# A change to a kernel

A Trainium2 kernel in Tile for eight cores. Each change is traced through the code before it is run; then its result is given, and at the end why.

## The inputs

From the reference program:

~~~python
D_MODEL = 1024
BATCH = 1
SEQ = 256
DEPTH = 1
GDN_HEADS = 4
GDN_DK = 128
GDN_DV = 128
HG_HEADS = 4
HG_DK = 128
HG_DV = 128
GDN_QK = GDN_HEADS * GDN_DK
GDN_V = GDN_HEADS * GDN_DV
HG_K = HG_HEADS * HG_DK
HG_V = HG_HEADS * HG_DV
D_MIX = GDN_V + HG_V
D_IN = 2 * GDN_QK + 2 * GDN_V + 2 * GDN_HEADS + 2 * HG_K + 2 * HG_V
CONV_K = 4
CHUNK = 64
N_EXPERTS = 64
N_GROUPS = 8
TOPK_GROUPS = 4
TOP_K = 8
D_EXPERT = 256
D_SHARED = 256
ROUTE_SCALE = 2.5
MOE_BLOCK = 128
EPS = 1e-6
kernel_name = "hybrid_gdn_hgrn2_moe_adaln"
_drawn_inputs = setup_float32
def setup_float32(seed: int = 0) -> dict:
    key = jax.random.key(0)
    ks = jax.random.split(key, 24)
    f32 = jnp.float32
    nrm = lambda k, s, sc: jax.random.normal(k, s, f32) * sc
    dt = jnp.exp(jax.random.uniform(ks[8], (DEPTH, GDN_HEADS), f32, np.log(1e-3), np.log(1e-1)))
    return {
        "x": nrm(ks[0], (BATCH, SEQ, D_MODEL), 1.0),
        "c": nrm(ks[1], (BATCH, D_MODEL), 1.0),
        "w_ada": nrm(ks[2], (DEPTH, D_MODEL, 6 * D_MODEL), 0.5 * D_MODEL ** -0.5),
        "b_ada": nrm(ks[3], (DEPTH, 6 * D_MODEL), 0.01),
        "norm1_w": 1.0 + nrm(ks[4], (DEPTH, D_MODEL), 0.02),
        "w_in": nrm(ks[5], (DEPTH, D_MODEL, D_IN), D_MODEL ** -0.5),
        "conv_w": nrm(ks[6], (DEPTH, CONV_K, 2 * GDN_QK + GDN_V), CONV_K ** -0.5),
        "gdn_a_log": jnp.log(jax.random.uniform(ks[7], (DEPTH, GDN_HEADS), f32, 1.0, 16.0)),
        "gdn_dt_bias": dt + jnp.log(-jnp.expm1(-dt)),
        "gdn_norm_w": 1.0 + nrm(ks[9], (DEPTH, GDN_DV), 0.02),
        "hg_lb": nrm(ks[10], (DEPTH + 1, HG_K), 0.1),
        "hg_norm_w": 1.0 + nrm(ks[11], (DEPTH, HG_V), 0.02),
        "w_out": nrm(ks[12], (DEPTH, D_MIX, D_MODEL), D_MIX ** -0.5),
        "norm2_w": 1.0 + nrm(ks[13], (DEPTH, D_MODEL), 0.02),
        "w_router": nrm(ks[14], (DEPTH, D_MODEL, N_EXPERTS), D_MODEL ** -0.5),
        "router_bias": nrm(ks[15], (DEPTH, N_EXPERTS), 0.01),
        "w_gate": nrm(ks[16], (DEPTH, N_EXPERTS, D_MODEL, D_EXPERT), D_MODEL ** -0.5),
        "w_up": nrm(ks[17], (DEPTH, N_EXPERTS, D_MODEL, D_EXPERT), D_MODEL ** -0.5),
        "w_down": nrm(ks[18], (DEPTH, N_EXPERTS, D_EXPERT, D_MODEL), D_EXPERT ** -0.5),
        "ws_gate": nrm(ks[19], (DEPTH, D_MODEL, D_SHARED), D_MODEL ** -0.5),
        "ws_up": nrm(ks[20], (DEPTH, D_MODEL, D_SHARED), D_MODEL ** -0.5),
        "ws_down": nrm(ks[21], (DEPTH, D_SHARED, D_MODEL), D_SHARED ** -0.5),
        "final_norm_w": 1.0 + nrm(ks[22], (D_MODEL,), 0.02),
    }
def setup_float32(seed=0):
    import zlib
    import numpy as np
    out = dict(_drawn_inputs(seed))
    spreads = {}
    factors = {'norm1_w': 3.298,
     'gdn_norm_w': 17.66,
     'hg_lb': 6.28,
     'hg_norm_w': 19.386,
     'final_norm_w': 7.884,
     'norm2_w': 7.533,
     'router_bias': 4.748}
    for name, (base, spread) in spreads.items():
        noise = np.random.default_rng([zlib.crc32(name.encode()), seed]).standard_normal(out[name].shape)
        drawn = base * np.exp(spread * noise) if base else spread * noise
        out[name] = __import__('jax').numpy.asarray(drawn.astype(out[name].dtype))
    for name, factor in factors.items():
        out[name] = (out[name] * factor).astype(out[name].dtype)
    return out
def setup_inputs():
    return {k: jnp.asarray(v).astype(jnp.bfloat16) for k, v in setup_float32(0).items()}
~~~

## The kernel

This version passes the check below. Parts that the changes do not touch are left out, as marked.

~~~python
from concourse import mybir
import concourse.bass as bass
A = ("core_a", "core_b", "hbm")
BF = mybir.dt.bfloat16
F32 = mybir.dt.float32
AF = mybir.ActivationFunctionType
OP = mybir.AluOpType
ET = mybir.EngineType
EPS = 1e-6
LNEXP = "natural_log_exp_and_others"
def input_shard_spec():
    return {
        "w_ada": (None, None, A),
        "w_gate": (None, A, None, None),
        "w_up": (None, A, None, None),
        "w_down": (None, A, None, None),
        "ws_gate": (None, None, A),
        "ws_up": (None, None, A),
        "ws_down": (None, A, None),
    }
def kernel(tc, ins, outs):
    nc = tc.nc
    V, S, G, T, SY = nc.vector, nc.scalar, nc.gpsimd, nc.tensor, nc.sync
    with tc.sbuf_pool(name="sb", bufs=1) as sb, tc.psum_pool(name="ps", bufs=8) as psp:
        def st(name, shape, dt=F32):
            return sb.tile(shape, dt, name=name)
        def bank(cols=512, dt=F32):
            return psp.tile([128, cols], dt, name="bk", tag="bk")
        def after(d, inst):
            tc.add_manual_dep(
                d.ins, inst.ins.name,
                mybir.DependencyInfo(mybir.DependencyClass.Sync, mybir.DependencyReason.DATA), reason="order")
            return d
# ... lines 34 to 38 left out
        h2_mine = st("h2_mine", [128, 8, 32], BF)
        h2_all = st("h2_all", [128, 8, 8, 32], BF)
        gt_mine = st("gt_mine", [64, 32], BF)
        gt_all = st("gt_all", [64, 8, 32], BF)
        mo_pay = st("mo_pay", [128, 8, 8, 32], BF)
        mo_rcv = st("mo_rcv", [128, 8, 256], BF)
        y_mine = st("y_mine", [128, 256], BF)
# ... lines 46 to 51 left out
        ) as cc:
# ... lines 53 to 55 left out
            def sm(name, shape, dt=F32):
                return mix.tile(shape, dt, name=name)
            early = early_cm.__enter__()
            def se(name, shape, dt=F32):
                return early.tile(shape, dt, name=name)
# ... lines 61 to 70 left out
            vecc = se("vecc", [8, 128], BF)
            vec = se("vec", [88, 128], BF)
            SY.dma_start(out=vecc[:], in_=ins["c"][0].rearrange("(k p) -> k p", p=128))
            wada = se("wada", [128, 8, 768], BF)
            wav = ins["w_ada"][0].rearrange("(k p) n -> p k n", p=128)
            for q in range(4):
                SY.dma_start(out=wada[:, 2 * q:2 * q + 2, :], in_=wav[:, 2 * q:2 * q + 2, :])
            x = se("x", [128, 2, 1024], BF)
            SY.dma_start(out=x[:], in_=ins["x"][0].rearrange("(t p) d -> p t d", p=128))
            S.dma_start(out=vec[24:72, :], in_=ins["b_ada"][0].rearrange("(k p) -> k p", p=128))
            S.dma_start(out=vec[0:8, :], in_=ins["norm1_w"][0].rearrange("(k p) -> k p", p=128))
            S.dma_start(out=vec[8:16, :], in_=ins["norm2_w"][0].rearrange("(k p) -> k p", p=128))
# ... lines 83 to 90 left out
            winv = ins["w_in"][0].rearrange("(k p) n -> p k n", p=128)
            wba = sm("wba", [128, 8, 8], BF)
            adt = st("adt", [128, 8], BF)
            xm = se("xm", [32, 1024], BF)
            wr = se("wr", [128, 8, 64], BF)
            rbias = st("rbias", [32, 64], BF)
            SY.dma_start(out=win[:, :, 1, :], in_=winv[:, :, bass.ds(woff + 512, 128)])
            wg, wu, wd = [], [], []
            last = []
            def load_expert(e, pool, gate=None):
                wg.append(pool.tile([128, 8, 256], BF, name=f"wg{e}"))
                wu.append(pool.tile([128, 8, 256], BF, name=f"wu{e}"))
                wd.append(pool.tile([128, 2, 1024], BF, name=f"wd{e}"))
                for dst, src in (
                    (wg[e], ins["w_gate"][0, e].rearrange("(k p) f -> p k f", p=128)),
                    (wu[e], ins["w_up"][0, e].rearrange("(k p) f -> p k f", p=128)),
                    (wd[e], ins["w_down"][0, e].rearrange("(j p) d -> p j d", p=128)),
                ):
                    d = SY.dma_start(out=dst[:], in_=src)
                    if len(last) >= 2:
                        after(d, last[-2])
                    if gate is not None:
                        after(d, gate)
                    last.append(d)
# ... lines 115 to 122 left out
            G.memset(ones2[:], 1.0)
            eps = st("eps", [128, 1])
            G.memset(eps[:], EPS)
            warm = sm("warm", [128, 512], BF)
            V.memset(warm[:], 1.0)
            def keep_warm(n):
                p = bank()
                for i in range(n):
                    T.matmul(p[:], warm[:, 0:128], warm[:], start=(i == 0), stop=(i == n - 1))
            masks = mixer_masks(nc, sm, ones, ones2, None, idf)
            keep_warm(6)
            pv = bank(1024, BF)
            vt = st("vt", [128, 96])
# ... lines 136 to 145 left out
            cab = st("cab", [128, 8, 2], BF)
            V.tensor_copy(out=cab[:, :, 0], in_=cs[:])
            V.tensor_tensor(cab[:, :, 1], cs[:], cab[:, :, 0], OP.subtract)
            pm = bank()
            first = True
            for k in range(8):
                for n in range(6):
# ... lines 153 to 166 left out
            after(SY.dma_start(out=xm[:], in_=ins["x"][0, bass.ds(pid * 32, 32), :]), modw)
            after(SY.dma_start(out=wr[:], in_=ins["w_router"][0].rearrange("(k p) n -> p k n", p=128)), modw)
            after(SY.dma_start(out=rbias[:], in_=ins["router_bias"][0:1, :].broadcast_to([32, 64])), modw)
            ssx = st("ssx", [128, 2])
            rsx = st("rsx", [128, 2])
            junk = se("junk", [128, 1024])
            for t in range(2):
                S.activation(out=junk[:], in_=x[:, t, :], func=AF.Square, accum_out=ssx[:, t:t + 1])
            S.activation(out=rsx[:], in_=ssx[:], func=AF.Ln, scale=1.0 / 1024, bias=eps[:])
            S.activation(out=rsx[:], in_=rsx[:], func=AF.Exp, scale=-0.5)
            prs = bank()
            for t in range(2):
                T.matmul(prs[:, t * 128:(t + 1) * 128], rsx[:, t:t + 1].broadcast_to([128, 128]), idf[:],
                         start=True, stop=True)
            rsb = st("rsb", [128, 256])
            S.activation(out=rsb[:], in_=prs[:, 0:256], func=AF.Copy)
            xrT = se("xrT", [128, 8, 256])
            h1T = sm("h1T", [128, 8, 2, 256], BF)
            for kk in range(2):
                pt = bank(1024, BF)
                for j in range(4):
                    for t in range(2):
                        T.transpose(pt[:, j * 256 + t * 128:j * 256 + t * 128 + 128],
                                    x[:, t, (kk * 4 + j) * 128:(kk * 4 + j + 1) * 128], idb[:])
                V.tensor_tensor(xrT[:, kk * 4:kk * 4 + 4, :], pt[:].rearrange("p (k t) -> p k t", k=4),
                                rsb[:].unsqueeze(1).broadcast_to([128, 4, 256]), OP.mult)
            pvb = bank(1024, BF)
            T.transpose(pvb[:, 0:88], vec[:], idb[0:88, 0:88])
# ... lines 195 to 199 left out
            AT = sm("AT", [128, 2, 128])
            G.memset(AT[:], 0.0)
            masks["AT"] = AT
            G.memset(o_pay[:], 0.0)
            cc.wait_inc(s_mod, inc, acquire=[mod_all[:]])
            modT = st("modT", [128, 48])
            modr = V.tensor_tensor(modT[:], mod_all[:].rearrange("p r f -> p (r f)"), baT, OP.add)
# ... lines 207 to 209 left out
            a2 = st("a2", [128, 8])
            V.scalar_tensor_tensor(a1[:], sc1, 1.0, n1T, OP.add, OP.mult)
            for k in range(8):
                S.activation(out=h1T[:, k, 0, :], in_=xrT[:, k, :], func=AF.Identity,
                             scale=a1[:, k:k + 1], bias=sh1[:, k:k + 1])
                V.tensor_scalar(xrT[:, k, :], xrT[:, k, :], a1[:, k:k + 1], sh1[:, k:k + 1], OP.mult, OP.add)
                (G if k in (2, 5) else V).tensor_tensor(h1T[:, k, 1, :], xrT[:, k, :], h1T[:, k, 0, :], OP.subtract)
            V.scalar_tensor_tensor(a2[:], sc2, 1.0, n2T, OP.add, OP.mult)
            wout = st("wout", [128, 8, 1024], BF)
            wov = ins["w_out"][0].rearrange("(k p) n -> p k n", p=128)
# ... lines 220 to 233 left out
                hsel[e_] = pids[e_] % 4
            esel = st("esel", [64, 8], BF)
            V.tensor_copy(out=esel[:], in_=idf[0:64, bass.ds(pids[ET.DVE] * 8, 8)])
            px = bank(1024, BF)
            for k in range(8):
                T.transpose(px[:, k * 32:(k + 1) * 32], xm[:, k * 128:(k + 1) * 128], idb[0:32, 0:32])
            xmT = st("xmT", [128, 256])
            wrf = st("wrf", [128, 8, 64])
            S.activation(out=xmT[:], in_=px[:, 0:256], func=AF.Copy)
            G.tensor_copy(out=wrf[:], in_=wr[:])
            early_cm.__exit__(None, None, None)
            for arm in tc.Switch(idx, 2):
                with tc.sbuf_pool(name=f"arm{arm}", bufs=1) as ap_:
                  sa_ = lambda name, shape, dt=F32: ap_.tile(shape, dt, name=name)
                  if arm == 0:
                    gdn(tc, nc, sa_, bank, win, wba, adt, h1T, cvT, gnT, masks, ones, idf, eps, o_pay, hsel)
                  else:
                    hg(tc, nc, sa_, bank, win, h1T, hnT, lbT, masks, ones, idf, eps, o_pay)
            mix_cm.__exit__(None, None, None)
            late_cm = tc.sbuf_pool(name="late", bufs=1, reuse_waits="tile")
            late = late_cm.__enter__()
            inc = cc.remote_dma_broadcast_einops(o_rcv[:], o_pay[:], remote_sem=s_o,
                                                 rearrange="R P S F -> S P R F")
            cc.wait_inc(s_o, inc, acquire=[o_rcv[:]])
            rB = st("rB", [128, 32])
            orcvd = V.tensor_tensor(rB[:], o_rcv[:, 4, 32:64], o_rcv[:, 5, 32:64], OP.add)
# ... lines 260 to 284 left out
            V.tensor_tensor(tmp[:], tmp[:], g1.unsqueeze(2).broadcast_to([128, 8, 32]), OP.mult)
            V.tensor_tensor(x1[:], tmp[:], xmT[:].rearrange("p (k i) -> p k i", k=8), OP.add)
            sq = st("sq", [128, 8, 32])
            V.tensor_tensor(sq[:], x1[:], x1[:], OP.mult)
            pq = bank()
            for k in range(8):
                T.matmul(pq[:, 0:32], ones[:], sq[:, k, :], start=(k == 0), stop=(k == 7))
            r2 = st("r2", [128, 32])
            S.activation(out=r2[:], in_=pq[:, 0:32], func=AF.Ln, scale=1.0 / 1024, bias=eps[:])
            S.activation(out=r2[:], in_=r2[:], func=AF.Exp, scale=-0.5)
            h2f = st("h2f", [128, 8, 32])
            V.tensor_tensor(h2f[:], x1[:], r2[:].unsqueeze(1).broadcast_to([128, 8, 32]), OP.mult)
            V.tensor_tensor(h2f[:], h2f[:], a2[:].unsqueeze(2).broadcast_to([128, 8, 32]), OP.mult)
            V.tensor_tensor(h2f[:], h2f[:], sh2.unsqueeze(2).broadcast_to([128, 8, 32]), OP.add)
            V.tensor_copy(out=h2_mine[:], in_=h2f[:])
            inc = cc.remote_dma_broadcast_einops(h2_all[:].rearrange("p r k i -> p r (k i)"),
                                                 h2_mine[:].rearrange("p k i -> p (k i)"),
                                                 remote_sem=s_h2, repeat="R p f -> S p R f")
            pr = bank()
            for k in range(8):
                T.matmul(pr[0:32, 0:64], h2f[:, k, :], wrf[:, k, :], start=(k == 0), stop=(k == 7))
            sc = st("sc", [32, 64])
            S.activation(out=sc[:], in_=pr[0:32, 0:64], func=AF.Exp, scale=-1.0)
            V.tensor_scalar_add(sc[:], sc[:], 1.0)
            V.reciprocal(sc[:], sc[:])
            sel = st("sel", [32, 8, 8])
# ... lines 311 to 336 left out
            inc2 = cc.remote_dma_broadcast_einops(gt_all[:], gt_mine[:], remote_sem=s_gt,
                                                  repeat="R p f -> S p R f")
            cc.wait_inc(s_h2, inc, acquire=[h2_all[:]])
            cc.wait_inc(s_gt, inc2, acquire=[gt_all[:]])
            for e in range(6, 8):
                load_expert(e, late)
            gtb = st("gtb", [128, 8, 8, 32], BF)
            for e2 in range(4):
                pg = bank()
                for j in range(2):
                    e = e2 * 2 + j
                    T.matmul(pg[:, j * 256:(j + 1) * 256], esel[:, e:e + 1].broadcast_to([64, 128]),
                             gt_all[:].rearrange("p r i -> p (r i)"), start=True, stop=True)
                S.activation(out=gtb[:, e2 * 2:e2 * 2 + 2].rearrange("p e r i -> p (e r i)"), in_=pg[:], func=AF.Copy)
            acc = [bank() for _ in range(4)]
            def accv(n):
                return acc[n // 2][:, (n % 2) * 256:(n % 2) * 256 + 256]
            pw = bank()
# ... lines 355 to 363 left out
                T.matmul(accv(n), wsd[:, n * 128:(n + 1) * 128], sa[:], start=(n % 2 == 0), stop=False,
                         skip_group_check=True)
            with tc.sbuf_pool(name="ex", bufs=3) as ex:
                for e in range(8):
                    ph, pu = bank(), bank()
                    for pp, w in ((ph, wg[e]), (pu, wu[e])):
                        for f in range(2):
                            for k in range(8):
                                T.matmul(pp[:, f * 256:(f + 1) * 256], w[:, k, f * 128:(f + 1) * 128],
                                         h2_all[:, :, k, :], start=(k == 0), stop=(k == 7))
                    sl = ex.tile([128, 2, 256], BF, name="sl")
                    S.activation(out=sl[:].rearrange("p f t -> p (f t)"), in_=ph[:], func=AF.Silu)
                    a_ = ex.tile([128, 2, 256], BF, name="a_")
                    V.tensor_tensor(a_[:].rearrange("p f t -> p (f t)"), sl[:].rearrange("p f t -> p (f t)"), pu[:], OP.mult)
                    b_ = ex.tile([128, 2, 256], BF, name="b_")
                    V.tensor_tensor(b_[:], a_[:], gtb[:, e].rearrange("p r i -> p (r i)").unsqueeze(1).broadcast_to([128, 2, 256]),
                                    OP.mult)
                    for n in range(8):
                        for f in range(2):
                            T.matmul(accv(n), wd[e][:, f, n * 128:(n + 1) * 128], b_[:, f, :], start=False,
                                     stop=(e == 7 and f == 1), skip_group_check=True)
            late_cm.__exit__(None, None, None)
            for q in range(4):
                src = acc[q][:].rearrange("p (k s i) -> p s k i", k=2, s=8)
                dst = mo_pay[:, :, 2 * q:2 * q + 2, :]
# ... lines 389 to 392 left out
            inc = cc.remote_dma_broadcast_einops(mo_rcv[:], mo_pay[:].rearrange("p s k i -> p s (k i)"),
                                                 remote_sem=s_mo, rearrange="R P S F -> S P R F")
            cc.wait_inc(s_mo, inc, acquire=[mo_rcv[:]])
            pf = bank()
            for r in range(8):
# ... lines 398 to 400 left out
                            g2.unsqueeze(2).broadcast_to([128, 8, 32]), OP.mult)
            V.tensor_tensor(x2[:], x2[:], x1[:], OP.add)
            sq2 = st("sq2", [128, 8, 32])
            V.tensor_tensor(sq2[:], x2[:], x2[:], OP.mult)
            pq2 = bank()
            for k in range(8):
                T.matmul(pq2[:, 0:32], ones[:], sq2[:, k, :], start=(k == 0), stop=(k == 7))
            r3 = st("r3", [128, 32])
            S.activation(out=r3[:], in_=pq2[:, 0:32], func=AF.Ln, scale=1.0 / 1024, bias=eps[:])
            S.activation(out=r3[:], in_=r3[:], func=AF.Exp, scale=-0.5)
            V.tensor_tensor(x2[:], x2[:], r3[:].unsqueeze(1).broadcast_to([128, 8, 32]), OP.mult)
            yT = st("yT", [128, 8, 32])
            V.tensor_tensor(yT[:], x2[:], fnT.unsqueeze(2).broadcast_to([128, 8, 32]), OP.mult)
            py = bank()
            for k in range(8):
                T.transpose(py[32 * (k // 2):32 * (k // 2) + 32, (k % 2) * 128:(k % 2) * 128 + 128], yT[:, k, :], idf[:])
            V.tensor_copy(out=y_mine[:], in_=py[:, 0:256])
            inc = cc.remote_dma_broadcast_einops(y_all[:], y_mine[:], remote_sem=s_y, repeat="R p f -> S p R f")
            cc.wait_inc(s_y, inc, acquire=[y_all[:]])
        ov = outs[0][0].rearrange("(r i) (q d) -> q i r d", i=32, q=4)
        for q in range(4):
            SY.dma_start(out=ov[q], in_=y_all[32 * q:32 * q + 32])
def silu(nc, st, name, out, src, n, eng=None):
    V, S = nc.vector, nc.scalar
    e = st(name + "_e", [128, n])
    S.activation(out=e[:], in_=src, func=AF.Exp, scale=-1.0)
    S.activation(out=e[:], in_=e[:], func=AF.Ln, bias=1.0)
    S.activation(out=e[:], in_=e[:], func=AF.Exp, scale=-1.0)
    (eng or V).tensor_tensor(out, e[:], src, OP.mult)
def mixer_masks(nc, st, ones, ones2, vt, idf):
    V, G = nc.vector, nc.gpsimd
    m = {}
    m["tri"] = st("tri", [128, 256])
    G.affine_select(out=m["tri"][:], in_=ones2[:], pattern=[[1, 256]], compare_op=OP.is_ge, fill=0.0, base=0,
                    channel_multiplier=-1)
    m["stri"] = st("stri", [128, 256])
    G.affine_select(out=m["stri"][:], in_=ones2[:], pattern=[[1, 256]], compare_op=OP.is_gt, fill=0.0, base=0,
                    channel_multiplier=-1)
    bd = {}
    for b in (16, 32, 64):
        t = st(f"bd{b}", [128, 128 // b, b])
        o2 = ones[:].rearrange("p (n b) -> p n b", b=b)
        G.affine_select(out=t[:], in_=o2, pattern=[[-b, 128 // b], [0, b]], compare_op=OP.is_ge, fill=0.0, base=0,
                        channel_multiplier=1)
        G.affine_select(out=t[:], in_=t[:], pattern=[[b, 128 // b], [0, b]], compare_op=OP.is_ge, fill=0.0,
                        base=b - 1, channel_multiplier=-1)
        bd[b] = t[:].rearrange("p n b -> p (n b)")
    m["off"] = {}
    for b, hi, lo in ((16, bd[32], bd[16]), (32, bd[64], bd[32]), (64, ones[:], bd[64])):
        m["off"][b] = st(f"off{b}", [128, 128])
        G.tensor_tensor(m["off"][b][:], hi, lo, OP.subtract)
    m["bd16"] = bd[16]
    m["bdN"] = st("bdN", [128, 128])
    G.affine_select(out=m["bdN"][:], in_=bd[16], pattern=[[-1, 128]], compare_op=OP.is_gt, fill=0.0, base=0,
                    channel_multiplier=1)
    mk = st("mk", [128, 8, 8])
    o8 = ones[:, 0:64].rearrange("p (n b) -> p n b", b=8)
    for h in range(2):
        sl = slice(64 * h, 64 * h + 64)
        G.affine_select(out=mk[sl], in_=o8[sl], pattern=[[-8, 8], [0, 8]], compare_op=OP.is_ge, fill=0.0, base=0,
                        channel_multiplier=1)
        G.affine_select(out=mk[sl], in_=mk[sl], pattern=[[8, 8], [1, 8]], compare_op=OP.is_ge, fill=0.0, base=0,
                        channel_multiplier=-1)
    m["mki"] = st("mki", [128, 64], mybir.dt.int32)
    G.tensor_copy(out=m["mki"][:], in_=mk[:].rearrange("p n b -> p (n b)"))
    m["scm"] = st("scm", [128, 256])
    G.memset(m["scm"][:], 1.0)
    G.memset(m["scm"][:].rearrange("p (n c) -> p n c", c=64)[:, :, 0:1], 0.0)
    return m
def gdn(tc, nc, st, bank, win, wba, adt, h1T, cvT, gnT, m, ones, idf, eps, o_pay, hsel):
    V, S, G, T = nc.vector, nc.scalar, nc.gpsimd, nc.tensor
    tri, stri, off = m["tri"], m["stri"], m["off"]
    def proj(dst, i):
        for k in range(8):
            for h in range(2):
                T.matmul(dst, win[:, k, i, :], h1T[:, k, h, :], start=(k == 0 and h == 0), stop=(k == 7 and h == 1))
# ... lines 477 to 492 left out
    V.tensor_copy(out=bac[:].rearrange("p t c -> p (t c)"), in_=pbt[:, 0:16])
# ... lines 494 to 496 left out
    V.tensor_copy(out=al[:, 0:1], in_=adt[:, bass.ds(hd, 1)])
    V.tensor_copy(out=al[:, 1:2], in_=adt[:, bass.ds(hd + 4, 1)])
# ... lines 499 to 501 left out
    V.tensor_copy(out=bsel[:], in_=bac[:, :, bass.ds(hd, 1)].squeeze(2))
    ea = st("ea", [128, 1])
    S.activation(out=ea[:], in_=al[:, 0:1], func=AF.Exp)
    S.activation(out=ab[:], in_=ab[:], func=AF.Exp)
    S.activation(out=ab[:], in_=ab[:], func=AF.Ln, bias=1.0)
    beta = st("beta", [128, 2])
    S.activation(out=beta[:], in_=bsel[:], func=AF.Exp, scale=-1.0)
    S.activation(out=beta[:], in_=beta[:], func=AF.Ln, bias=1.0)
    S.activation(out=beta[:], in_=beta[:], func=AF.Exp, scale=-1.0)
# ... lines 511 to 513 left out
    pg = bank()
# ... lines 515 to 522 left out
    T.matmul(pgc[:, 1:2], tri[:, 0:128], gg[:, 1:2], start=False, stop=True)
    def conv_v(out, src, c):
        V.tensor_scalar(out[:], src, cvT[:, 4 * c + 3:4 * c + 4], None, OP.mult)
        for s in (1, 2, 3):
            V.scalar_tensor_tensor(out[:, s:256], src[:, 0:256 - s], cvT[:, 4 * c + 3 - s:4 * c + 4 - s],
                                   out[:, s:256], OP.mult, OP.add)
# ... lines 529 to 535 left out
    conv_v(vc, pV[:, 0:256], 2)
    vv = st("vv", [128, 256])
    silu(nc, st, "vs", vv[:], vc[:], 256, G)
    pG = bank()
    proj(pG[:, 0:256], 3)
    gc = st("gc", [128, 2])
    V.tensor_copy(out=gc[:], in_=pgc[:, 0:2])
    bb = st("bb", [128, 256])
    S.activation(out=bb[:], in_=pg[:, 256:512], func=AF.Copy)
    DT = st("DT", [128, 384])
    DN = st("DN", [128, 2, 128])
# ... lines 547 to 551 left out
    S.activation(out=DT[:], in_=DT[:], func=AF.Exp)
    S.activation(out=DN[:], in_=DN[:], func=AF.Exp, scale=-1.0)
    DS = st("DS", [128, 2, 128])
    DX = st("DX", [128, 128])
    DI = st("DI", [128, 256])
    sb_ = st("sb_", [128, 2, 128])
    DbT = st("DbT", [128, 2, 128])
    def two(ap):
        return ap.unsqueeze(1).broadcast_to([128, 2, 128])
    G.tensor_tensor(sb_[:], bb[:].rearrange("p (a t) -> p a t", a=2), two(stri[:, 0:128]), OP.mult)
# ... lines 562 to 571 left out
    S.activation(out=rn[:, 0], in_=pss[:, 0:256], func=AF.Ln, bias=eps[:])
    S.activation(out=rn[:, 0], in_=rn[:, 0], func=AF.Exp, scale=-0.5)
# ... lines 574 to 576 left out
        T.matmul(pkk[:, a * 128:(a + 1) * 128], ks[:, a * 128:(a + 1) * 128], ks[:, a * 128:(a + 1) * 128],
                 start=True, stop=True)
    T.matmul(pkk[:, 256:384], ks[:, 0:128], ks[:, 128:256], start=True, stop=True)
    kd2 = pkk[:, 0:256].rearrange("p (a t) -> p a t", a=2)
    LbT = st("LbT", [128, 2, 128])
    Lb = st("Lb", [128, 2, 128])
    V.tensor_tensor(LbT[:], kd2, DbT[:], OP.mult)
    V.tensor_tensor(Lb[:], kd2, DN[:], OP.mult)
    LT = st("LT", [128, 2, 128])
# ... lines 586 to 594 left out
    LX = st("LX", [128, 128])
    rv = st("rv", [128, 2, 128])
    at = st("at", [128, 384])
    def f_qsilu():
        silu(nc, st, "qs", qs[:], qc[:], 256, G)
        sqq = f_qsilu.s = st("sqq", [128, 256])
        G.tensor_tensor(sqq[:], qs[:], qs[:], OP.mult)
        V.tensor_tensor(LX[:], pkk[:, 256:384], DX[:], OP.mult)
    def f_rv():
        p = bank()
        for t in range(2):
            T.transpose(p[:, t * 128:(t + 1) * 128], vv[:, t * 128:(t + 1) * 128], idf[:])
        for t in range(2):
            V.tensor_scalar(rv[:, t, :], p[:, t * 128:(t + 1) * 128], beta[:, t:t + 1], None, OP.mult)
    def f_qn():
        p = bank()
        T.matmul(p[:, 0:256], ones[:], f_qsilu.s[:], start=True, stop=True)
        S.activation(out=rn[:, 1], in_=p[:, 0:256], func=AF.Ln, bias=eps[:])
        S.activation(out=rn[:, 1], in_=rn[:, 1], func=AF.Exp, scale=-0.5)
        V.scalar_tensor_tensor(qs[:], qs[:], 128 ** -0.5, rn[:, 1], OP.mult, OP.mult)
        G.tensor_tensor(DI[:, 0:256].rearrange("p (a t) -> p a t", a=2),
                        DT[:, 0:256].rearrange("p (a t) -> p a t", a=2), two(tri[:, 0:128]), OP.mult)
    def f_kq():
        p = bank()
        for a in range(2):
            T.matmul(p[:, a * 128:(a + 1) * 128], ks[:, a * 128:(a + 1) * 128], qs[:, a * 128:(a + 1) * 128],
                     start=True, stop=True)
        T.matmul(p[:, 256:384], ks[:, 0:128], qs[:, 128:256], start=True, stop=True)
        V.tensor_tensor(at[:, 0:256], p[:, 0:256], DI[:, 0:256], OP.mult)
        V.tensor_tensor(at[:, 256:384], p[:, 256:384], DT[:, 256:384], OP.mult)
    def f_gate():
        silu(nc, st, "gs", gate[:], pG[:, 0:256], 256)
        G.tensor_scalar(gate[:], gate[:], gnT, None, OP.mult)
    def ab(name, parts, evac):
        for a in range(2):
            p = bank()
            for i, (l, r) in enumerate(parts):
                T.matmul(p[:, i * 128:(i + 1) * 128], l[:, a, :], r[:, a, :], start=True, stop=True)
            evac(a, p)
    def t2(name, n=None):
        return st(name, [128, 2, 128] if n is None else [128, 2, n, 128])
    def copy2(o):
        n = 2 if len(o.shape) == 4 else 1
        def f(a, p):
            dst = o[:, a].rearrange("p n t -> p (n t)") if n == 2 else o[:, a]
            if a == 0:
                V.tensor_copy(out=dst, in_=p[:, 0:n * 128])
            else:
                S.activation(out=dst, in_=p[:, 0:n * 128], func=AF.Copy)
        return f
# ... lines 645 to 659 left out
    def ev8(a, p):
        V.tensor_tensor(I8[:, a], p[:, 0:128], idf[:], OP.add)
# ... lines 662 to 667 left out
    TT, TN = s4[:, :, 0, :], s4[:, :, 1, :]
    fills = {16: f_kq, 32: f_gate, 64: None}
    for b in (16, 32, 64):
# ... lines 671 to 674 left out
        if b != 64:
            nx = t2(f"m{b}", 2)
            def evm(a, p, nx=nx, TT=TT, TN=TN, prev=s4):
                V.tensor_tensor(nx[:, a].rearrange("p n t -> p (n t)"), prev[:, a].rearrange("p n t -> p (n t)"),
                                p[:, 0:256], OP.subtract)
            ab(f"m{b}", [(n, TT), (TT, n)], evm)
            s4 = nx
            TT, TN = nx[:, :, 0, :], nx[:, :, 1, :]
        else:
            nx = t2("m64")
            def evl(a, p, nx=nx, TT=TT):
                V.tensor_tensor(nx[:, a], TT[:, a], p[:, 0:128], OP.subtract)
            ab("m64", [(n, TT)], evl)
            TT = nx
    pu = bank()
    T.matmul(pu[:, 0:128], TT[:, 0, :], rv[:, 0, :], start=True, stop=True)
    u = st("u", [128, 2, 128])
    V.tensor_copy(out=u[:, 0, :], in_=pu[:, 0:128])
# ... lines 693 to 701 left out
    V.tensor_copy(out=u[:, 1, :], in_=pu2[:, 0:128])
    T.matmul(po[:, 128:256], u[:, 1, :], at[:, 128:256], start=False, stop=True)
    osq = st("osq", [128, 256])
    S.activation(out=osq[:], in_=po[:, 0:256], func=AF.Square)
# ... lines 706 to 708 left out
    S.activation(out=ro[:], in_=pos[:, 0:256], func=AF.Ln, scale=1.0 / 128, bias=eps[:])
    S.activation(out=ro[:], in_=ro[:], func=AF.Exp, scale=-0.5)
# ... lines 711 to 714 left out
def hg(tc, nc, st, bank, win, h1T, hnT, lbT, m, ones, idf, eps, o_pay):
    V, S, G, T = nc.vector, nc.scalar, nc.gpsimd, nc.tensor
# ... lines 717 to 722 left out
    S.activation(out=le[:], in_=le[:], func=AF.Exp)
# ... lines 724 to 742 left out
    S.activation(out=vv[:].rearrange("p t v -> p (t v)"), in_=pvv[:, 0:256], func=AF.Copy)
    e1 = st("e1", [128, 256])
    sg = st("sg", [128, 256])
    S.activation(out=e1[:], in_=pf[:, 0:256], func=AF.Exp, scale=-1.0)
    V.tensor_scalar(e1[:], e1[:], 3e38, None, OP.min)
    S.activation(out=sg[:], in_=e1[:], func=AF.Ln, bias=1.0)
    S.activation(out=sg[:], in_=sg[:], func=AF.Exp, scale=-1.0)
    lf = st("lf", [128, 256])
    S.activation(out=lf[:], in_=sg[:], func=AF.Ln, scale=oml[:], bias=lb[:])
# ... lines 752 to 763 left out
    V.tensor_copy(out=ref[:, :, 1:8], in_=bc[:, :, 0:7, 7])
    mid = st("mid", [128, 32])
    V.tensor_copy(out=mid[:].rearrange("p (n i) -> p n i", n=4), in_=bc[:, :, :, 3])
# ... lines 767 to 776 left out
    S.activation(out=dq[:].rearrange("p a m j -> p (a m j)"), in_=dq[:].rearrange("p a m j -> p (a m j)"), func=AF.Exp)
    eb = st("eb", [128, 256])
    S.activation(out=eb[:], in_=b[:], func=AF.Exp)
    def fl(i):
        return dq[:, i].rearrange("p m j -> p (m j)")
# ... lines 782 to 796 left out
        S.activation(out=kx[:, i - 1, :, 0:n], in_=kx[:, i - 1, :, 0:n], func=AF.Exp)
# ... lines 798 to 810 left out
        sl = slice(64 * h, 64 * h + 64)
        V.tensor_copy(out=AT[sl, :, 64 * h + 8:64 * h + 64],
                      in_=pa[sl, 0:128].rearrange("p (a t) -> p a t", a=2)[:, :, 8:64])
        for pr in range(2):
# ... lines 815 to 819 left out
    V.tensor_copy(out=kt2[:].rearrange("p t d -> p (t d)"), in_=pkt[:, 0:256])
# ... lines 821 to 823 left out
    for pr in range(2):
# ... lines 825 to 841 left out
    S.activation(out=osq[:], in_=po[:, 0:256], func=AF.Square)
# ... lines 843 to 846 left out
    S.activation(out=o_pay[:, :, 32:64], in_=pos[:, 0:256].rearrange("p (s i) -> p s i", s=8), func=AF.Copy)
~~~

## The check

Each version is built for the chip and then run in the instruction-level simulator with its race detector on. The run must end, and the outputs must be finite and agree with the reference within bounds. A version can fail by a data race, a semaphore race, a deadlock, NaN or inf, wrong values, a read of memory that it has not written, or a refusal by the build. The simulator fills memory that was never written with NaN and refuses most reads of bytes that still belong to an earlier tile. Tile gives a tile its slot at its first write; tiles of one tag take their slots in the order in which the code first writes them, while other ready work may be reordered; a deadlock over slots is found when the kernel is built.

## Change 1, to the kernel above

~~~diff
--- before.py
+++ after.py
@@ -71,12 +71,12 @@
             vecc = se("vecc", [8, 128], BF)
             vec = se("vec", [88, 128], BF)
             SY.dma_start(out=vecc[:], in_=ins["c"][0].rearrange("(k p) -> k p", p=128))
+            x = se("x", [128, 2, 1024], BF)
+            SY.dma_start(out=x[:], in_=ins["x"][0].rearrange("(t p) d -> p t d", p=128))
             wada = se("wada", [128, 8, 768], BF)
             wav = ins["w_ada"][0].rearrange("(k p) n -> p k n", p=128)
             for q in range(4):
                 SY.dma_start(out=wada[:, 2 * q:2 * q + 2, :], in_=wav[:, 2 * q:2 * q + 2, :])
-            x = se("x", [128, 2, 1024], BF)
-            SY.dma_start(out=x[:], in_=ins["x"][0].rearrange("(t p) d -> p t d", p=128))
             S.dma_start(out=vec[24:72, :], in_=ins["b_ada"][0].rearrange("(k p) -> k p", p=128))
             S.dma_start(out=vec[0:8, :], in_=ins["norm1_w"][0].rearrange("(k p) -> k p", p=128))
             S.dma_start(out=vec[8:16, :], in_=ins["norm2_w"][0].rearrange("(k p) -> k p", p=128))
@@ -91,7 +91,7 @@
             winv = ins["w_in"][0].rearrange("(k p) n -> p k n", p=128)
             wba = sm("wba", [128, 8, 8], BF)
             adt = st("adt", [128, 8], BF)
-            xm = se("xm", [32, 1024], BF)
+            xm = st("xm", [32, 1024], BF)
             wr = se("wr", [128, 8, 64], BF)
             rbias = st("rbias", [32, 64], BF)
             SY.dma_start(out=win[:, :, 1, :], in_=winv[:, :, bass.ds(woff + 512, 128)])
@@ -123,13 +123,12 @@
             G.memset(ones2[:], 1.0)
             eps = st("eps", [128, 1])
             G.memset(eps[:], EPS)
-            warm = sm("warm", [128, 512], BF)
+            warm = st("warm", [128, 512], BF)
             V.memset(warm[:], 1.0)
             def keep_warm(n):
                 p = bank()
                 for i in range(n):
                     T.matmul(p[:], warm[:, 0:128], warm[:], start=(i == 0), stop=(i == n - 1))
-            masks = mixer_masks(nc, sm, ones, ones2, None, idf)
             keep_warm(6)
             pv = bank(1024, BF)
             vt = st("vt", [128, 96])
@@ -146,6 +145,23 @@
             cab = st("cab", [128, 8, 2], BF)
             V.tensor_copy(out=cab[:, :, 0], in_=cs[:])
             V.tensor_tensor(cab[:, :, 1], cs[:], cab[:, :, 0], OP.subtract)
+            ssx = st("ssx", [128, 2])
+            rsx = st("rsx", [128, 2])
+            junk = se("junk", [128, 1024])
+            for t in range(2):
+                S.activation(out=junk[:], in_=x[:, t, :], func=AF.Square, accum_out=ssx[:, t:t + 1])
+            S.activation(out=rsx[:], in_=ssx[:], func=AF.Ln, scale=1.0 / 1024, bias=eps[:])
+            S.activation(out=rsx[:], in_=rsx[:], func=AF.Exp, scale=-0.5)
+            xrT = se("xrT", [128, 8, 256])
+            h1T = sm("h1T", [128, 8, 2, 256], BF)
+            pts = []
+            for kk in range(2):
+                pt = bank(1024, BF)
+                pts.append(pt)
+                for j in range(4):
+                    for t in range(2):
+                        T.transpose(pt[:, j * 256 + t * 128:j * 256 + t * 128 + 128],
+                                    x[:, t, (kk * 4 + j) * 128:(kk * 4 + j + 1) * 128], idb[:])
             pm = bank()
             first = True
             for k in range(8):
@@ -167,28 +183,15 @@
             after(SY.dma_start(out=xm[:], in_=ins["x"][0, bass.ds(pid * 32, 32), :]), modw)
             after(SY.dma_start(out=wr[:], in_=ins["w_router"][0].rearrange("(k p) n -> p k n", p=128)), modw)
             after(SY.dma_start(out=rbias[:], in_=ins["router_bias"][0:1, :].broadcast_to([32, 64])), modw)
-            ssx = st("ssx", [128, 2])
-            rsx = st("rsx", [128, 2])
-            junk = se("junk", [128, 1024])
-            for t in range(2):
-                S.activation(out=junk[:], in_=x[:, t, :], func=AF.Square, accum_out=ssx[:, t:t + 1])
-            S.activation(out=rsx[:], in_=ssx[:], func=AF.Ln, scale=1.0 / 1024, bias=eps[:])
-            S.activation(out=rsx[:], in_=rsx[:], func=AF.Exp, scale=-0.5)
+            masks = mixer_masks(nc, sm, ones, ones2, None, idf)
             prs = bank()
             for t in range(2):
                 T.matmul(prs[:, t * 128:(t + 1) * 128], rsx[:, t:t + 1].broadcast_to([128, 128]), idf[:],
                          start=True, stop=True)
             rsb = st("rsb", [128, 256])
             S.activation(out=rsb[:], in_=prs[:, 0:256], func=AF.Copy)
-            xrT = se("xrT", [128, 8, 256])
-            h1T = sm("h1T", [128, 8, 2, 256], BF)
             for kk in range(2):
-                pt = bank(1024, BF)
-                for j in range(4):
-                    for t in range(2):
-                        T.transpose(pt[:, j * 256 + t * 128:j * 256 + t * 128 + 128],
-                                    x[:, t, (kk * 4 + j) * 128:(kk * 4 + j + 1) * 128], idb[:])
-                V.tensor_tensor(xrT[:, kk * 4:kk * 4 + 4, :], pt[:].rearrange("p (k t) -> p k t", k=4),
+                V.tensor_tensor(xrT[:, kk * 4:kk * 4 + 4, :], pts[kk][:].rearrange("p (k t) -> p k t", k=4),
                                 rsb[:].unsqueeze(1).broadcast_to([128, 4, 256]), OP.mult)
             pvb = bank(1024, BF)
             T.transpose(pvb[:, 0:88], vec[:], idb[0:88, 0:88])
@@ -210,10 +213,11 @@
             a2 = st("a2", [128, 8])
             V.scalar_tensor_tensor(a1[:], sc1, 1.0, n1T, OP.add, OP.mult)
             for k in range(8):
-                S.activation(out=h1T[:, k, 0, :], in_=xrT[:, k, :], func=AF.Identity,
+                S.activation(out=xrT[:, k, :], in_=xrT[:, k, :], func=AF.Identity,
                              scale=a1[:, k:k + 1], bias=sh1[:, k:k + 1])
-                V.tensor_scalar(xrT[:, k, :], xrT[:, k, :], a1[:, k:k + 1], sh1[:, k:k + 1], OP.mult, OP.add)
-                (G if k in (2, 5) else V).tensor_tensor(h1T[:, k, 1, :], xrT[:, k, :], h1T[:, k, 0, :], OP.subtract)
+                V.tensor_copy(out=h1T[:, k, 0, :], in_=xrT[:, k, :])
+                (G if k in (1, 3, 5) else V).tensor_tensor(h1T[:, k, 1, :], xrT[:, k, :], h1T[:, k, 0, :],
+                                                           OP.subtract)
             V.scalar_tensor_tensor(a2[:], sc2, 1.0, n2T, OP.add, OP.mult)
             wout = st("wout", [128, 8, 1024], BF)
             wov = ins["w_out"][0].rearrange("(k p) n -> p k n", p=128)
@@ -234,12 +238,7 @@
                 hsel[e_] = pids[e_] % 4
             esel = st("esel", [64, 8], BF)
             V.tensor_copy(out=esel[:], in_=idf[0:64, bass.ds(pids[ET.DVE] * 8, 8)])
-            px = bank(1024, BF)
-            for k in range(8):
-                T.transpose(px[:, k * 32:(k + 1) * 32], xm[:, k * 128:(k + 1) * 128], idb[0:32, 0:32])
-            xmT = st("xmT", [128, 256])
             wrf = st("wrf", [128, 8, 64])
-            S.activation(out=xmT[:], in_=px[:, 0:256], func=AF.Copy)
             G.tensor_copy(out=wrf[:], in_=wr[:])
             early_cm.__exit__(None, None, None)
             for arm in tc.Switch(idx, 2):
@@ -249,6 +248,18 @@
                     gdn(tc, nc, sa_, bank, win, wba, adt, h1T, cvT, gnT, masks, ones, idf, eps, o_pay, hsel)
                   else:
                     hg(tc, nc, sa_, bank, win, h1T, hnT, lbT, masks, ones, idf, eps, o_pay)
+            px = bank(1024, BF)
+            for k in range(8):
+                T.transpose(px[:, k * 32:(k + 1) * 32], xm[:, k * 128:(k + 1) * 128], idb[0:32, 0:32])
+            xmT = st("xmT", [128, 256])
+            S.activation(out=xmT[:], in_=px[:, 0:256], func=AF.Copy)
+            pqr = bank()
+            for k in range(8):
+                T.matmul(pqr[0:32, 0:64], sh2[:, k:k + 1].broadcast_to([128, 32]), wrf[:, k, :], start=(k == 0),
+                         stop=(k == 7))
+            qrow = st("qrow", [32, 64])
+            V.tensor_copy(out=qrow[:], in_=pqr[0:32, 0:64])
+            keep_warm(10)
             mix_cm.__exit__(None, None, None)
             late_cm = tc.sbuf_pool(name="late", bufs=1, reuse_waits="tile")
             late = late_cm.__enter__()
@@ -285,26 +296,29 @@
             V.tensor_tensor(tmp[:], tmp[:], g1.unsqueeze(2).broadcast_to([128, 8, 32]), OP.mult)
             V.tensor_tensor(x1[:], tmp[:], xmT[:].rearrange("p (k i) -> p k i", k=8), OP.add)
             sq = st("sq", [128, 8, 32])
-            V.tensor_tensor(sq[:], x1[:], x1[:], OP.mult)
+            xa = st("xa", [128, 8, 32])
+            S.activation(out=sq[:], in_=x1[:], func=AF.Square)
+            V.tensor_tensor(xa[:], x1[:], a2[:].unsqueeze(2).broadcast_to([128, 8, 32]), OP.mult)
+            sqr = st("sqr", [128, 32])
+            V.tensor_reduce(out=sqr[:], in_=sq[:].rearrange("p k i -> p i k"), axis=mybir.AxisListType.X, op=OP.add)
             pq = bank()
+            T.matmul(pq[:, 0:32], ones[:], sqr[:], start=True, stop=True)
+            T.matmul(pq[:, 32:33], sqr[:].unsqueeze(1).broadcast_to([128, 4, 32]), ones[:, 0:1], start=True, stop=True)
+            pr = bank()
             for k in range(8):
-                T.matmul(pq[:, 0:32], ones[:], sq[:, k, :], start=(k == 0), stop=(k == 7))
-            r2 = st("r2", [128, 32])
-            S.activation(out=r2[:], in_=pq[:, 0:32], func=AF.Ln, scale=1.0 / 1024, bias=eps[:])
+                T.matmul(pr[0:32, 0:64], xa[:, k, :], wrf[:, k, :], start=(k == 0), stop=(k == 7))
+            r2 = st("r2", [128, 33])
+            S.activation(out=r2[:], in_=pq[:, 0:33], func=AF.Ln, scale=1.0 / 1024, bias=eps[:])
             S.activation(out=r2[:], in_=r2[:], func=AF.Exp, scale=-0.5)
-            h2f = st("h2f", [128, 8, 32])
-            V.tensor_tensor(h2f[:], x1[:], r2[:].unsqueeze(1).broadcast_to([128, 8, 32]), OP.mult)
-            V.tensor_tensor(h2f[:], h2f[:], a2[:].unsqueeze(2).broadcast_to([128, 8, 32]), OP.mult)
-            V.tensor_tensor(h2f[:], h2f[:], sh2.unsqueeze(2).broadcast_to([128, 8, 32]), OP.add)
-            V.tensor_copy(out=h2_mine[:], in_=h2f[:])
+            V.tensor_tensor(xa[:], xa[:], r2[:, 0:32].unsqueeze(1).broadcast_to([128, 8, 32]), OP.mult)
+            V.tensor_tensor(h2_mine[:], xa[:], sh2.unsqueeze(2).broadcast_to([128, 8, 32]), OP.add)
             inc = cc.remote_dma_broadcast_einops(h2_all[:].rearrange("p r k i -> p r (k i)"),
                                                  h2_mine[:].rearrange("p k i -> p (k i)"),
                                                  remote_sem=s_h2, repeat="R p f -> S p R f")
-            pr = bank()
-            for k in range(8):
-                T.matmul(pr[0:32, 0:64], h2f[:, k, :], wrf[:, k, :], start=(k == 0), stop=(k == 7))
+            lg = st("lg", [32, 64])
+            V.scalar_tensor_tensor(lg[:], pr[0:32, 0:64], r2[0:32, 32:33], qrow[:], OP.mult, OP.add)
             sc = st("sc", [32, 64])
-            S.activation(out=sc[:], in_=pr[0:32, 0:64], func=AF.Exp, scale=-1.0)
+            S.activation(out=sc[:], in_=lg[:], func=AF.Exp, scale=-1.0)
             V.tensor_scalar_add(sc[:], sc[:], 1.0)
             V.reciprocal(sc[:], sc[:])
             sel = st("sel", [32, 8, 8])
@@ -337,17 +351,8 @@
             inc2 = cc.remote_dma_broadcast_einops(gt_all[:], gt_mine[:], remote_sem=s_gt,
                                                   repeat="R p f -> S p R f")
             cc.wait_inc(s_h2, inc, acquire=[h2_all[:]])
-            cc.wait_inc(s_gt, inc2, acquire=[gt_all[:]])
             for e in range(6, 8):
                 load_expert(e, late)
-            gtb = st("gtb", [128, 8, 8, 32], BF)
-            for e2 in range(4):
-                pg = bank()
-                for j in range(2):
-                    e = e2 * 2 + j
-                    T.matmul(pg[:, j * 256:(j + 1) * 256], esel[:, e:e + 1].broadcast_to([64, 128]),
-                             gt_all[:].rearrange("p r i -> p (r i)"), start=True, stop=True)
-                S.activation(out=gtb[:, e2 * 2:e2 * 2 + 2].rearrange("p e r i -> p (e r i)"), in_=pg[:], func=AF.Copy)
             acc = [bank() for _ in range(4)]
             def accv(n):
                 return acc[n // 2][:, (n % 2) * 256:(n % 2) * 256 + 256]
@@ -364,24 +369,44 @@
                 T.matmul(accv(n), wsd[:, n * 128:(n + 1) * 128], sa[:], start=(n % 2 == 0), stop=False,
                          skip_group_check=True)
             with tc.sbuf_pool(name="ex", bufs=3) as ex:
-                for e in range(8):
+                acts = []
+                def gate_up(e):
                     ph, pu = bank(), bank()
                     for pp, w in ((ph, wg[e]), (pu, wu[e])):
                         for f in range(2):
                             for k in range(8):
                                 T.matmul(pp[:, f * 256:(f + 1) * 256], w[:, k, f * 128:(f + 1) * 128],
                                          h2_all[:, :, k, :], start=(k == 0), stop=(k == 7))
-                    sl = ex.tile([128, 2, 256], BF, name="sl")
-                    S.activation(out=sl[:].rearrange("p f t -> p (f t)"), in_=ph[:], func=AF.Silu)
-                    a_ = ex.tile([128, 2, 256], BF, name="a_")
-                    V.tensor_tensor(a_[:].rearrange("p f t -> p (f t)"), sl[:].rearrange("p f t -> p (f t)"), pu[:], OP.mult)
+                    sl = ex.tile([128, 512], BF, name="sl")
+                    S.activation(out=sl[:], in_=ph[:], func=AF.Silu)
+                    a_ = ex.tile([128, 512], BF, name="a_")
+                    V.tensor_tensor(a_[:], sl[:], pu[:], OP.mult)
+                    acts.append(a_)
+                def down(e):
                     b_ = ex.tile([128, 2, 256], BF, name="b_")
-                    V.tensor_tensor(b_[:], a_[:], gtb[:, e].rearrange("p r i -> p (r i)").unsqueeze(1).broadcast_to([128, 2, 256]),
+                    V.tensor_tensor(b_[:], acts[e][:].rearrange("p (f t) -> p f t", f=2),
+                                    gtb[:, e].rearrange("p r i -> p (r i)").unsqueeze(1).broadcast_to([128, 2, 256]),
                                     OP.mult)
                     for n in range(8):
                         for f in range(2):
                             T.matmul(accv(n), wd[e][:, f, n * 128:(n + 1) * 128], b_[:, f, :], start=False,
                                      stop=(e == 7 and f == 1), skip_group_check=True)
+                gate_up(0)
+                gate_up(1)
+                cc.wait_inc(s_gt, inc2, acquire=[gt_all[:]])
+                gtb = st("gtb", [128, 8, 8, 32], BF)
+                for e2 in range(4):
+                    pg = bank()
+                    for j in range(2):
+                        e = e2 * 2 + j
+                        T.matmul(pg[:, j * 256:(j + 1) * 256], esel[:, e:e + 1].broadcast_to([64, 128]),
+                                 gt_all[:].rearrange("p r i -> p (r i)"), start=True, stop=True)
+                    S.activation(out=gtb[:, e2 * 2:e2 * 2 + 2].rearrange("p e r i -> p (e r i)"), in_=pg[:], func=AF.Copy)
+                for e in range(8):
+                    if e + 2 < 8:
+                        gate_up(e + 2)
+                    down(e)
+                S.preload_act_table_set(LNEXP)
             late_cm.__exit__(None, None, None)
             for q in range(4):
                 src = acc[q][:].rearrange("p (k s i) -> p s k i", k=2, s=8)
@@ -401,20 +426,20 @@
                             g2.unsqueeze(2).broadcast_to([128, 8, 32]), OP.mult)
             V.tensor_tensor(x2[:], x2[:], x1[:], OP.add)
             sq2 = st("sq2", [128, 8, 32])
-            V.tensor_tensor(sq2[:], x2[:], x2[:], OP.mult)
+            xf = st("xf", [128, 8, 32])
+            S.activation(out=sq2[:], in_=x2[:], func=AF.Square)
+            V.tensor_tensor(xf[:], x2[:], fnT.unsqueeze(2).broadcast_to([128, 8, 32]), OP.mult)
+            sqr2 = st("sqr2", [128, 32])
+            V.tensor_reduce(out=sqr2[:], in_=sq2[:].rearrange("p k i -> p i k"), axis=mybir.AxisListType.X, op=OP.add)
             pq2 = bank()
-            for k in range(8):
-                T.matmul(pq2[:, 0:32], ones[:], sq2[:, k, :], start=(k == 0), stop=(k == 7))
-            r3 = st("r3", [128, 32])
-            S.activation(out=r3[:], in_=pq2[:, 0:32], func=AF.Ln, scale=1.0 / 1024, bias=eps[:])
-            S.activation(out=r3[:], in_=r3[:], func=AF.Exp, scale=-0.5)
-            V.tensor_tensor(x2[:], x2[:], r3[:].unsqueeze(1).broadcast_to([128, 8, 32]), OP.mult)
-            yT = st("yT", [128, 8, 32])
-            V.tensor_tensor(yT[:], x2[:], fnT.unsqueeze(2).broadcast_to([128, 8, 32]), OP.mult)
+            T.matmul(pq2[:, 0:1], sqr2[:].unsqueeze(1).broadcast_to([128, 4, 32]), ones[:, 0:1], start=True, stop=True)
             py = bank()
             for k in range(8):
-                T.transpose(py[32 * (k // 2):32 * (k // 2) + 32, (k % 2) * 128:(k % 2) * 128 + 128], yT[:, k, :], idf[:])
-            V.tensor_copy(out=y_mine[:], in_=py[:, 0:256])
+                T.transpose(py[32 * (k // 2):32 * (k // 2) + 32, (k % 2) * 128:(k % 2) * 128 + 128], xf[:, k, :], idf[:])
+            r3 = st("r3", [128, 1])
+            S.activation(out=r3[:], in_=pq2[:, 0:1], func=AF.Ln, scale=1.0 / 1024, bias=eps[:])
+            S.activation(out=r3[:], in_=r3[:], func=AF.Exp, scale=-0.5)
+            V.tensor_scalar(y_mine[:], py[:, 0:256], r3[:], None, OP.mult)
             inc = cc.remote_dma_broadcast_einops(y_all[:], y_mine[:], remote_sem=s_y, repeat="R p f -> S p R f")
             cc.wait_inc(s_y, inc, acquire=[y_all[:]])
         ov = outs[0][0].rearrange("(r i) (q d) -> q i r d", i=32, q=4)
@@ -536,8 +561,6 @@
     conv_v(vc, pV[:, 0:256], 2)
     vv = st("vv", [128, 256])
     silu(nc, st, "vs", vv[:], vc[:], 256, G)
-    pG = bank()
-    proj(pG[:, 0:256], 3)
     gc = st("gc", [128, 2])
     V.tensor_copy(out=gc[:], in_=pgc[:, 0:2])
     bb = st("bb", [128, 256])
@@ -577,6 +600,8 @@
         T.matmul(pkk[:, a * 128:(a + 1) * 128], ks[:, a * 128:(a + 1) * 128], ks[:, a * 128:(a + 1) * 128],
                  start=True, stop=True)
     T.matmul(pkk[:, 256:384], ks[:, 0:128], ks[:, 128:256], start=True, stop=True)
+    pG = bank()
+    proj(pG[:, 0:256], 3)
     kd2 = pkk[:, 0:256].rearrange("p (a t) -> p a t", a=2)
     LbT = st("LbT", [128, 2, 128])
     Lb = st("Lb", [128, 2, 128])
~~~

### Trace

1. Hunks in order.
- `x` and its load move ahead of `wada` on the SY queue.
- `xm` moves from `early` to `sb`; `warm` from `mix` to `sb`.
- `mixer_masks` moves after the modulation DMAs.
- The sum of squares (`ssx`, `rsx`, `junk`) and the x transposes (`pts`, two banks) move ahead of `pm`.
- The h1 split becomes an in-place ACT, a DVE cast and a subtract on G for k in 1, 3, 5.
- `px`/`xmT` move after the Switch; `pqr`, `qrow` and `keep_warm(10)` are new.
- Norm 2 and the router use `xa`, `sqr`, `pq[:, 32:33]`, `r2` [128,33] and `lg`.
- The experts are pipelined: `gate_up`, `down`, and later `wait_inc(s_gt)`, `pg` and `gtb`; a table preload is added.
- The final norm uses `xf`, `sqr2`, and `r3` [128,1] applied after the transposes.
- In gdn, `pG` moves after `pkk`.

2. Early moves. `x` is written by its DMA and then read by the Square passes and transposes; Tile tracks that read-after-write. `eps` is memset above both. `idb` has its defining line left out. `masks["AT"] = AT` still follows `masks = mixer_masks(...)`. The printed uses of `masks` are in the arms, later. Lines 136 to 145 and 153 to 166 are not printed.

3. Banks around `pm`. Do the two held `pts` starve the pool of 8? Each bf16 tile is 1024*2 = 2048 bytes, one bank. `pts[0]`, `pts[1]`, `pm` and then `prs` make four known holders. `prs` is released by the `rsb` copy, and `pts` by the two multiplies that follow it. The multiplies need `rsb`, which needs only `rsx` and `idf`. No cycle appears among the printed holders.

4. h1 split. For k=0, ACT writes `xrT[:, 0, :] = a1*xr + sh1` in place, DVE casts it into `h1T[:, 0, 0, :]`, and a subtract writes the remainder. k=3 puts the subtract on G, k=7 on V. All operands are SBUF, so G touches no PSUM. The high and low parts still sum to the fp32 value. `early_cm.__exit__` comes after these reads.

5. `px` after the Switch. Its operands are `xm` and `idb`, and it is copied to `xmT`. `xm` was in `early` before the change, but `xm = st("xm", [32, 1024], BF)` now puts it in `sb`, so that lifetime holds. Is `idb` in a pool that is still open? The allocation is left out; nothing printed places it in `early`, so no fault can be drawn. `wr`, which does stay in `early`, is copied by G to `wrf` (in `sb`) before the exit. `warm` is in `sb` and alive for `keep_warm(10)`, whose bank has no reader and is released after its last matmul.

6. `pqr`. The stationary operand is `sh2[:, k:k+1]` broadcast to [128,32], the moving one `wrf[:, k, :]` [128,64], and the output is [32,64]. k=0 starts, k=3 adds, k=7 stops, alone in its bank. `qrow` reads exactly [32,64].

7. Norm 2. `sq[:].rearrange("p k i -> p i k")` reduced along X gives [128,32], matching `sqr`. The ones matmul gives the token sums on every partition in columns 0 to 31. The second matmul has stationary [128,4,32], that is 128 columns, and moving [128,1], giving [128,1] in which partition 32q+i holds token i. Does its start damage columns 0 to 31? The Trainium skill's PSUM page says that a starting matmul clears the written bits of the bank, not its data; neither group accumulates afterwards, so all 33 columns read by the Ln are written. The 512 fp32 columns of a bank hold 33 easily. `r2[:, 0:33]` is fully written.

8. Router algebra. Before: logits = sum((x1*r*a2 + sh2)*w). Now `pr` = sum(x1*a2*w) from `xa`, then `lg = pr * r2[0:32, 32:33] + qrow`. The scalar is token i on partition i, so the two agree up to fp32 rounding. The in-place `xa` multiply must follow the `pr` matmuls, and Tile holds that write-after-read. `scalar_tensor_tensor` has one PSUM tensor (`pr`), with `qrow` in SBUF; the two-PSUM rule is met. `h2_mine` is written directly in bf16 before its broadcast.

9. Semaphores. `inc2` is still issued before `cc.wait_inc(s_gt, inc2, ...)`. Could moving the wait let cores block one another? Each core sends h2 and gt before its own s_h2 wait, and gate_up(0) and (1) need only h2 and weights, so neither of these two sends depends on the moved wait. `gt_all` is first read by the `pg` matmuls, after the wait that acquires it. The sole reader of `gtb` is `down`, whose first call follows the fill.

10. Expert slots. `acc` holds four banks. gate_up(0) and (1) take ph0, pu0, ph1, pu1: eight in all, `pw` being done. The first `pg` waits for a free bank: ph0 goes at Silu 0 and pu0 at `a_` 0, neither of which needs `pg`. Each `pg` then goes at its ACT copy. gate_up(2) takes two banks and down(0) none. At e=3, gate_up(5) needs banks whose releases are Silu and `a_` of experts 3 and 4, already issued. The last trips, e=6 and 7, only call `down`.

11. `ex`, 3 slots per tag. `a_` 0, 1, 2 are written before down(0). `a_` 3, in gate_up(3), reuses slot 0, whose reader, the `b_` 0 product, comes earlier in code. `a_` 7 waits for `b_` 4, from down(4), which precedes gate_up(7) at e=5. `b_` 3 waits for down(0)'s matmuls, already issued. `sl` has one reader just after it. No slot cycle. The last expert's f=1 matmul still stops, and `acc` starts in the shared-expert loop, unchanged.

12. `preload_act_table_set(LNEXP)`. It writes no tile. Whether the scheduler may put it ahead of a Silu cannot be seen; the Trainium skill says a back-end pass puts a table load before every activation that needs one, so values do not depend on it.

13. Final norm. `pq2[:, 0:1]` holds token i on partition 32q+i. `py` places transpose k at partitions 32*(k//2): k=0 at 0, k=3 at 32, k=7 at 96, so partition 32q+i is token i, the row `r3` scales. Columns 0 to 255 are all filled by k%2. `fnT` runs along partition and k before the transpose, so the product is x2*fn*r3 as before. `tensor_scalar` has one PSUM input and writes bf16 to SBUF.

14. gdn `pG`. Its only printed reader is `f_gate`, run as the fill at b=32, after the moved `proj`. The bank is held for a shorter time, so pressure falls.

15. Space. `sb` gains `xm` 2048, `warm` 1024, `qrow` 256, `sqr` and `sqr2` 128 each, `lg` 256; `xa` replaces `h2f`, `xf` replaces `yT`, `r2` grows by one column and `r3` shrinks. That is under 4 KiB, with 1 KiB returned by `mix`. The total cannot be formed with expert placement left out.

16. Weighing. No fault follows from the printed lines. The riskiest new access is `px` reading `xm` after `early` closes, closed by `xm = st("xm", [32, 1024], BF)`; next is the `pg` bank wait, closed by Silu and `a_` of expert 0. What remains is the unseen home of `idb`, the unformed space total and the three-dimensional stationary operand. The forecast is a pass.

Verdict before the run: it passes the check (chance of passing: 76 in 100).

### Result

The version was refused by the build.

~~~text
AssertionError: matmul: the stationary operand (lhsT) lowers to [[32, 128], [0, 4], [1, 32]], which must be a [K, M] pattern with exactly one free dimension (got 3 dims including the partition dim); slice or rearrange lhsT so its free dims merge (the compiler back end: "RHS AP can only have one free dimension")
~~~

## Trying a fix

The build refuses a matmul whose stationary pattern is [[32, 128], [0, 4], [1, 32]]: 128 partitions at the row step 32 of `sqr`, then four repeats at step 0, then 32 columns. Steps 0 and 1 cannot merge into one free dimension, since 32 columks followed by a return to the first are no single step. The change introduced this with `sqr[:].unsqueeze(1).broadcast_to([128, 4, 32])`, and wrote the same form for `sqr2` under `pq2[:, 0:1]`. The other printed stationary broadcasts keep one free dimension. A repair must lay the four copies out in memory as 128 adjacent columns. The first four rows of `sq` and `sq2` can hold them, because no printed line reads either tile after its reduce; new tiles would need more SBUF.

~~~diff
--- before.py
+++ after.py
@@ -304,5 +304,6 @@
             pq = bank()
             T.matmul(pq[:, 0:32], ones[:], sqr[:], start=True, stop=True)
-            T.matmul(pq[:, 32:33], sqr[:].unsqueeze(1).broadcast_to([128, 4, 32]), ones[:, 0:1], start=True, stop=True)
+            V.tensor_copy(out=sq[:, 0:4, :], in_=sqr[:].unsqueeze(1).broadcast_to([128, 4, 32]))
+            T.matmul(pq[:, 32:33], sq[:, 0:4, :].rearrange("p a i -> p (a i)"), ones[:, 0:1], start=True, stop=True)
             pr = bank()
             for k in range(8):
@@ -433,5 +434,6 @@
             V.tensor_reduce(out=sqr2[:], in_=sq2[:].rearrange("p k i -> p i k"), axis=mybir.AxisListType.X, op=OP.add)
             pq2 = bank()
-            T.matmul(pq2[:, 0:1], sqr2[:].unsqueeze(1).broadcast_to([128, 4, 32]), ones[:, 0:1], start=True, stop=True)
+            V.tensor_copy(out=sq2[:, 0:4, :], in_=sqr2[:].unsqueeze(1).broadcast_to([128, 4, 32]))
+            T.matmul(pq2[:, 0:1], sq2[:, 0:4, :].rearrange("p a i -> p (a i)"), ones[:, 0:1], start=True, stop=True)
             py = bank()
             for k in range(8):
~~~

Rows 0 to 3 of each tile are 4*32 = 128 adjacent fp32 columns, so the grouped view lowers to one free dimension. Tile orders each copy after the reduce that reads the tile and before the matmul. No bytes of SBUF are added. The refusal stopped the build early, so a fault of slots, total space or a pool lifetime in left-out lines may still show; a pass is more likely than not. Chance of passing: 78 in 100.

The patched version was refused by the build.

~~~text
(Matmult: I-1775)Source Kernel "test_kernel:timed_kernel"File "kernel.py",line 440 [INTERNAL_ERROR] [NCC_IBIR151] PSUM partition on transpose matrix multiplication outputs must be 0, got partition 32 instead! - Please open a support ticket at https:/issues/new. You may also be able to obtain more information using the 'XLA_IR_DEBUG' and 'XLA_HLO_DEBUG' environment variables.
~~~

### A second try, on top of the first

The first refusal is gone; this one it hid. The message names line 440 and a transpose output at PSUM partition 32. Counted from the hunk header at 426, plus the copy added earlier, line 440 is `T.transpose(py[32 * (k // 2):...], xf[:, k, :], idf[:])`; k=2 is the first to start at 32. The passing kernel had the same outputs with `yT`; the change renamed the input and moved the scale after it. The printed lines do not show why the build accepted it then. One repair is to start the output at partition 0. With the four even blocks adjacent in `xf`, then the four odd ones, one 128-column transpose per parity puts token i of k=2q+j on partition 32q+i, as before. No other printed transpose starts above partition 0.

~~~diff
--- before.py
+++ after.py
@@ -430,5 +430,8 @@
             xf = st("xf", [128, 8, 32])
             S.activation(out=sq2[:], in_=x2[:], func=AF.Square)
-            V.tensor_tensor(xf[:], x2[:], fnT.unsqueeze(2).broadcast_to([128, 8, 32]), OP.mult)
+            for j in range(2):
+                V.tensor_tensor(xf[:, 4 * j:4 * j + 4, :], x2[:].rearrange("p (q j) i -> p j q i", j=2)[:, j],
+                                fnT.rearrange("p (q j) -> p j q", j=2)[:, j].unsqueeze(2).broadcast_to([128, 4, 32]),
+                                OP.mult)
             sqr2 = st("sqr2", [128, 32])
             V.tensor_reduce(out=sqr2[:], in_=sq2[:].rearrange("p k i -> p i k"), axis=mybir.AxisListType.X, op=OP.add)
@@ -437,6 +440,6 @@
             T.matmul(pq2[:, 0:1], sq2[:, 0:4, :].rearrange("p a i -> p (a i)"), ones[:, 0:1], start=True, stop=True)
             py = bank()
-            for k in range(8):
-                T.transpose(py[32 * (k // 2):32 * (k // 2) + 32, (k % 2) * 128:(k % 2) * 128 + 128], xf[:, k, :], idf[:])
+            for j in range(2):
+                T.transpose(py[:, j * 128:(j + 1) * 128], xf[:, 4 * j:4 * j + 4, :].rearrange("p q i -> p (q i)"), idf[:])
             r3 = st("r3", [128, 1])
             S.activation(out=r3[:], in_=pq2[:, 0:1], func=AF.Ln, scale=1.0 / 1024, bias=eps[:])
~~~

Both transposes now write 128 partitions from partition 0, and their input is 4*32 = 128 adjacent columns, one free dimension. Columns 0 to 127 hold even k and 128 to 255 odd k, the order that `y_mine` and `ov` expect. The products read `x2` and `fnT` at a step of two blocks, which likely lowers. The run may still meet wrong values or a race that the two refusals hid. Chance of passing: 80 in 100.

The patched version passed the check.

The run confirms that the patched version passes the check; it was not run on a chip. "This one it hid" is not proven: the passing kernel had those outputs, and the first patch itself may have brought the refusal out. The patch cures both refusals for the check and adds no needless order. It gives up the eight-block transpose and the single `xf` product. No run tested the `xf` layout alone. A separate tile for the repeated sums was another place. The first try's "must" was too strong: in the router norm only `r2[0:32, 32:33]` is read, so `sqr[:]` alone could have been the stationary operand, with a 32-row output and an Ln of its own; no run tested that.

## Why change 1 failed

In a matmul without `perf_mode`, as all are here, the stationary operand may have one free dimension only, once its free dims merge; the build's first message states the rule. Before the change `ones[:]` was the stationary operand of both norms and the squares were the moving one, so no repeated block had to be loaded as weights.

The second rule is also the build's: it refused a transpose whose output starts above PSUM partition 0. The kernel before the change passed with outputs at partitions 32, 64 and 96, so the printed runs do not show when the build applies this rule. They show only that the first patched version met it, and that two transposes starting at partition 0 passed.

On a chip. The build refuses this version, so no program exists and nothing reaches a chip.

The trace in hindsight. Step 7 went wrong. It wrote "stationary [128,4,32], that is 128 columns" and counted elements, assuming that a stationary operand may have two free dimensions. It then tested the written bits, the bank's capacity and the columns read, but not the form of the operand. Step 13 used the result of the twin on `sqr2` without examining its operand. Step 16 listed "the three-dimensional stationary operand" as remaining, yet no step had followed it up. Step 4 was loose too: the low part is rounded to bf16, so the two parts sum to the fp32 value only up to that rounding; this had no part in the refusals.

The printed code offered a contrast. `rsx[:, t:t + 1].broadcast_to([128, 128])` is a single step-0 run, and the slices of `warm`, `win` and `wd` are single runs. The moving operand `h2_all[:, :, k, :]` does keep two free dimensions, but it is rhs. Writing out the [step, count] pairs would have marked the new lhsT as a form with no precedent in the printed code.

Step 13 worked out the rows of `py` correctly, but did not ask whether a transpose may start there. The passing kernel gave no reason to doubt it, so the second refusal could hardly be foreseen from the printed lines. The patched version avoids the question by starting both outputs at partition 0.

To carry over. When a change gives a matmul a new stationary operand through `unsqueeze` and `broadcast_to`, write out its [step, count] pairs and confirm that the free dimensions merge into one. A step-0 repeat in front of a contiguous run does not merge, though a single broadcast column does. Where the layout allows it, start a transpose's output at PSUM partition 0.
